# A change to a kernel

A Trainium2 kernel in raw Bass. Each change is traced through the code before it is run; then its result is given, and at the end why.

## The inputs

From the reference program:

~~~python
D_MODEL = 1024
BATCH = 1
SEQ = 512
DEPTH = 2
CHUNK = 64
Q_BLOCK = 128
HEAD_DIM = 64
HEADS_FOX = 6
HEADS_SB = 5
HEADS_DSA = 5
IDX_HEADS = 8
IDX_DIM = 64
DSA_TOPK_MAX = 256
D_FF = 4 * D_MODEL
PLE_DIM = 256
ROPE_THETA = 10000.0
LN_EPS = 1e-5
N_BRANCH = 3
NEG = -1e30
DEEPNORM_ALPHA = (2 * DEPTH) ** 0.25
DEEPNORM_BETA = (8 * DEPTH) ** -0.25
W_FOX = HEADS_FOX * HEAD_DIM
W_SB = HEADS_SB * HEAD_DIM
W_DSA = HEADS_DSA * HEAD_DIM
IN_SPLITS = (W_FOX, W_FOX, W_FOX, HEADS_FOX,
             W_SB, W_SB, W_SB,
             W_DSA, HEAD_DIM, HEAD_DIM,
             IDX_HEADS * IDX_DIM, IDX_DIM, IDX_HEADS,
             N_BRANCH * D_MODEL)
C_IN = sum(IN_SPLITS)
D_NSA = 512
D_LRU = 512
D_CONV = 512
D_MIX = D_NSA + D_LRU + D_CONV
N_HEADS = D_NSA // HEAD_DIM
N_KV = 2
N_REP = N_HEADS // N_KV
KV_W = N_KV * HEAD_DIM
L_CMP = 32
S_CMP = 16
CMP_HIDDEN = 256
L_SLC = 64
K_SEL = 16
WINDOW = 512
LRU_BLOCKS = 8
LRU_BLOCK_W = D_LRU // LRU_BLOCKS
LRU_CONV = 4
def setup_inputs(seed=0):
    out = dict(first_inputs(seed))
    for name, value in second_inputs(seed + 1).items():
        if name != "x":
            out[name + "_2"] = value
    return out
def setup_inputs(seed=0):
    import zlib
    import numpy as np
    out = dict(_drawn_inputs(seed))
    spreads = {}
    factors = {'b_forget': 2.748,
     'norm_g_2': 3.154,
     'b_gate_2': 22.011,
     'cmp_pos_2': 8.0,
     'lru_b_a_2': 25.983,
     'lru_b_i_2': 8.0,
     'conv_dw_b_2': 5.063,
     'conv_ln_g_2': 8.0,
     'conv_ln_b_2': 8.0,
     'final_g_2': 8.051,
     'lru_conv_b_2': 2.795}
    for name, (base, spread) in spreads.items():
        noise = np.random.default_rng([zlib.crc32(name.encode()), seed]).standard_normal(out[name].shape)
        drawn = base * np.exp(spread * noise) if base else spread * noise
        out[name] = __import__('jax').numpy.asarray(drawn.astype(out[name].dtype))
    for name, factor in factors.items():
        out[name] = (out[name] * factor).astype(out[name].dtype)
    return out
~~~

## The kernel

This version passes the check below. Parts that the changes do not touch are left out, as marked.

~~~python
from contextlib import ExitStack
import math
import numpy as np
import concourse.bass as bass
from concourse import mybir
F32 = mybir.dt.float32
F32R = mybir.dt.float32r
BF16 = mybir.dt.bfloat16
I32 = mybir.dt.int32
ALU = mybir.AluOpType
ACT = mybir.ActivationFunctionType
AX = mybir.AxisListType.X
P = 128
SEQ = 512
D = 1024
KT = D // P
QB = SEQ // P
HD = 64
SLOTS = 4
# ... lines 20 to 51 left out
B_CMP1 = 36
# ... lines 53 to 58 left out
CONV_K, LRU_K = 31, 4
UC_W, UP_W = CONV_K - 1 + SEQ, LRU_K - 1 + SEQ
NBLK = 31
NB2 = 2 * NBLK
RMS_EPS = 1e-6
PB_G, PB_BG, PB_BA, PB_BI, PB_LAM, PB_LCW, PB_LCB = 0, 8, 9, 13, 17, 21, 37
PB_DW, PB_DWB, PB_LNG, PB_LNB, PB_POS, PB_N = 41, 165, 169, 173, 177, 209
# ... lines 66 to 68 left out
def plan(nc, ctx):
    S = Plan()
    S.nc = nc
# ... lines 72 to 76 left out
    S.raw = [at(f"w_raw{s}", [P, W], F32, 4 * s) for s in range(SLOTS)]
    S.wh = [at(f"w_hi{s}", [P, W], F32R, 16 + 4 * s) for s in range(SLOTS)]
    S.wl = [at(f"w_lo{s}", [P, W], F32R, 32 + 4 * s) for s in range(SLOTS)]
    S.xh = at("x_hi", [P, KT * SEQ], F32R, 48)
    S.xl = at("x_lo", [P, KT * SEQ], F32R, 64)
    S.gates = at("gates", [P, 3 * KT * SEQ], F32, 80)
    S.ml = at("merged_lo", [P, KT * SEQ], F32R, 80)
    S.plep = at("ple_proj", [P, KT * SEQ], F32, 80)
    S.qkv = at("proj", [P, A_NPROJ * SEQ], F32, 96)
    S.t = at("ln_in", [P, KT * SEQ], F32, 96)
    S.yacc = at("ffn_sum", [P, KT * SEQ], F32, 96)
    S.praw = at("p_raw", [P, 2 * SEQ], F32, 112)
    S.ph = at("p_hi", [P, 2 * SEQ], F32R, 116)
    S.pl = at("p_lo", [P, 2 * SEQ], F32R, 120)
    S.r = [at(f"idx_relu{e}", [P, SEQ], F32, 96 + 2 * e) for e in range(2)]
    S.sacc = at("idx_sum", [P, 9 * P], F32, 100)
    S.nz0 = at("neg_abs", [P, SEQ], F32, 128)
    S.score = at("idx_score", [P, 9 * P], F32, 140)
    S.dmask = at("sparse_mask", [P, 9 * P], BF16, 144.5)
    S.rh = at("rhs_hi", [P, KT * SEQ], F32R, 130)
    S.rl = at("rhs_lo", [P, KT * SEQ], F32R, 146)
    S.vt = at("v_tok", [P, QB * A_NVT * P], F32, 148)
    S.otok = at("o_tok", [P, QB * D], F32, 162)
    S.mh = at("merged_hi", [P, KT * SEQ], F32R, 162)
    S.cos = at("cos", [P, SEQ], F32, 178)
    S.sin = at("sin", [P, SEQ], F32, 180)
    S.con = at("constants", [P, C_N], F32, 182)
    S.ones = at("ones", [P, P], F32, 185.75)
    S.negones = at("neg_ones", [P, P], F32, 186.25)
    S.idb = at("ident_bf", [P, P], BF16, 186.75)
    S.causb = at("causal_bf", [P, P], BF16, 187)
    S.strictb = at("strict_bf", [P, P], BF16, 187.25)
    S.chunkb = at("chunk_bf", [P, P], BF16, 187.5)
    S.wk = [at(f"work{n}", [P, SEQ], F32, WK + 2 * n) for n in range(8)]
    S.sp = at("softplus_sum", [P, 10 * P], F32, WK + 6)
    S.stk_w = at("stick_weights", [P, 10 * P], F32, WK + 11)
    S.c = at("log_f_sum", [P, SEQ], F32, WK + 16)
# ... lines 114 to 117 left out
    S.prmA = small("params_a", DEPTH * PA_N)
    S.cur = small("params_cur", PA_N)
    S.nm = [small(f"neg_max{e}", 1) for e in range(4)]
    S.rs = [small(f"row_sum{e}", 1) for e in range(4)]
    S.rinv = [small(f"row_inv{e}", 1) for e in range(2)]
    S.top = [small(f"top8_{b}", 8) for b in range(3)]
    S.tick = small("tick", 32)
    S.eps = small("ln_eps", 1)
    S.res = at("residual", [P, KT * SEQ], F32, 80)
    S.q = at("b_q", [P, 4 * SEQ], F32, 96)
    S.kv = {n: at(f"b_{n}", [P, SEQ], F32, 104 + 2 * i) for i, n in enumerate(("kc", "ks", "kw", "vc", "vs", "vw", "gl"))}
    S.vbd = at("cmp_values", [P, 2 * 4 * HD], F32, 104)
    S.vtok = {"s": at("b_vs_tok", [P, SEQ], F32, 174.75), "w": at("b_vw_tok", [P, SEQ], F32, 112)}
    S.gate = at("b_gate_tok", [P, QB * 3 * B_HEADS], F32, 116)
    S.cmx, S.csum = (at(f"cmp_{n}", [P, QB * B_HEADS], F32, 116.5 + d) for n, d in (("max", 0), ("sum", 0.25)))
    S.mnh, S.mnl = at("nsa_hi", [P, 4 * SEQ], F32R, 96), at("nsa_lo", [P, 4 * SEQ], F32R, 104)
    S.zl, S.zc, S.zn = (at(f"silu_z_{n}", [P, 4 * SEQ], F32, 118 + 8 * i) for i, n in enumerate(("lru", "conv", "nsa")))
    S.uc = at("glu_out", [P, 4 * UC_W], F32, 142)
    S.ls = at("lru_tanh", [P, 4 * SEQ], F32, 142)
    S.ot2 = at("b_o_tok", [P, QB * 512], F32, 142)
    S.cacc = at("conv_sum", [P, 4 * SEQ], F32, 150.5)
    S.up = at("lru_in", [P, 4 * UP_W], F32, 158.5)
    S.la = at("lru_log_a", [P, 4 * SEQ], F32, 158.5)
    S.xc = at("lru_conv", [P, 4 * SEQ], F32, 166.75)
    S.hkh, S.hkl = (at(f"cmp_hid_k_{n}", [P, 2 * NB2], F32R, 176.75 + d) for n, d in (("hi", 0), ("lo", 0.5)))
    S.kcb = at("cmp_keys", [P, HD], F32, 177.75)
    S.blk = [at(f"cmp_blocks_{n}", [P, 16 * NB2], F32, WK + 4 * i) for i, n in enumerate("kv")]
    S.lri, S.lrt = at("lru_i", [P, 4 * SEQ], F32, 48), at("lru_tmp", [P, 4 * SEQ], F32, 64)
    S.lnsq = [S.kv["vc"], S.kv["vw"]]
    S.hvh, S.hvl = (at(f"cmp_hid_v_{n}", [P, SEQ], F32R, WK + 2 * i) for i, n in ((1, "hi"), (2, "lo")))
    S.pos = at("positions", [P, SEQ], I32, WK + 8)
    S.prmB = at("params_b", [P, SEQ], F32, WK + 16)
    S.cmask = small("cmp_mask", QB * 32)
    S.curB = small("params_b_cur", PB_N)
    S.lam = [small(f"lam{n}", 4) for n in range(5)]
    S.rg = [small(f"gate_inv{e}", 1) for e in range(2)]
    S.eps2, S.halfpi, S.tiny = small("rms_eps", 1), small("half_pi", 1), small("tiny", 1)
    S.ps = [nc.alloc_psum_tensor(f"bank{n}", [P, SEQ], F32) for n in range(8)]
    S.X = S.ps[4:]
    def sem(name):
        return ctx.enter_context(nc.semaphore(name))
    def ring(name):
        return [sem(f"{name}{s}") for s in range(SLOTS)]
    S.raw_landed, S.hi_ready, S.lo_ready = ring("raw_landed"), ring("hi_ready"), ring("lo_ready")
    S.unit_done, S.bank_free = ring("unit_done"), ring("bank_free")
    S.sem = sem
    S.con_landed = sem("con_landed")
    S.x_ready = sem("x_ready")
    S.scaled = sem("scaled")
    S.rot_ready = sem("rot_ready")
    S.rope_done = sem("rope_done")
    S.vt_ready = sem("vt_ready")
    S.vt_done = sem("vt_done")
    S.logf_in = sem("logf_in")
    S.logf_out = sem("logf_out")
    S.idx_ready = sem("idx_ready")
    S.relu_done = sem("relu_done")
    S.idx_acc = sem("idx_acc")
    S.mask_ready = sem("mask_ready")
    S.fox_staged = sem("fox_staged")
    S.fox_aug = sem("fox_aug")
# ... lines 179 to 220 left out
    S.bvt_done = sem("bvt_done")
    S.gl_done = sem("gl_done")
# ... lines 223 to 228 left out
    S.lru_gate = sem("lru_gate")
    S.nla_ready = sem("nla_ready")
    S.s_ready = sem("s_ready")
    S.a_ready = sem("a_ready")
    S.b2_ready = sem("b2_ready")
    S.beta_ready = sem("beta_ready")
    S.lru_done = sem("lru_done")
# ... lines 236 to 241 stand in the diff
    S.cs_ready = sem("cs_ready")
    S.cexp_in = sem("cexp_in")
    S.cexp_out = sem("cexp_out")
    S.cp_ready = sem("cp_ready")
    S.cpt_ready = sem("cpt_ready")
    S.cpt_copied = sem("cpt_copied")
    S.oc_ready = sem("oc_ready")
    S.oc_done = sem("oc_done")
    S.dw_done = sem("dw_done")
    S.cl_mean = sem("cl_mean")
    S.cl_d = sem("cl_d")
    S.cl_sq = sem("cl_sq")
    S.cl_var = sem("cl_var")
# ... lines 255 to 291 left out
def pe_unit(S, pe, u, g, out, rh, rl, ready=None, n0=0):
    s = u % SLOTS
    pe.wait_ge(S.lo_ready[s], g + 1)
# ... lines 295 to 300 left out
def pe_tile(S, s, w, out, rh, rl, k, first, last, lo=0, hi=P):
    nc = S.nc
    wh, wl = (t[s][lo:hi, w * P:(w + 1) * P] for t in (S.wh, S.wl))
    xh, xl = (t[lo:hi, k * SEQ:(k + 1) * SEQ] if isinstance(k, int) else t[lo:hi, bass.ds(k * SEQ, SEQ)] for t in (rh, rl))
# ... lines 305 to 307 left out
def act_split(S, act, u, g):
    s = u % SLOTS
    act.wait_ge(S.raw_landed[s], 16 * (g + 2))
    S.nc.scalar.activation(S.wh[s][:, :], S.raw[s][:, :], ACT.Copy).then_inc(S.hi_ready[s], 1)
def sp_stream(S, sp, w_dram, groups):
    for s in range(SLOTS):
        sp.dma_start(S.raw[s][:, :], w_dram[s]).then_inc(S.raw_landed[s], 16)
    with sp.Fori(1, groups) as g:
        for s in range(SLOTS):
            sp.wait_ge(S.lo_ready[s], g)
            src = w_dram[bass.ds(g * SLOTS + s, 1), :, :].rearrange("a p n -> (a p) n")
            sp.dma_start(S.raw[s][:, :], src).then_inc(S.raw_landed[s], 16)
def pool_split(S, pool, groups):
    with pool.Fori(0, groups) as g:
        for s in range(SLOTS):
            pool.wait_ge(S.hi_ready[s], g + 1)
            S.nc.gpsimd.tensor_tensor(S.wl[s][:, :], S.raw[s][:, :], S.wh[s][:, :].bitcast(F32),
                                      ALU.subtract).then_inc(S.lo_ready[s], 1)
def attn_pe(S, pe, Z, n0, steps, ident, fill=None):
    nc = S.nc
    N = len(steps)
    def scores(n):
        if n >= 2:
            pe.wait_ge(Z.p, n0 + n - 1)
        for i, (lhsT, rhs, c, w) in enumerate(steps[n].qk):
            m = nc.tensor.matmul(S.X[n % 2][:, c:c + w], lhsT, rhs, start=(i == 0), stop=(i == len(steps[n].qk) - 1),
                                 skip_group_check=True)
# ... lines 335 to 450 left out
def stk_pe(S, pe, n0, q, k, v, fill=None):
    nc = S.nc
    def z(n):
# ... lines 454 to 456 left out
        nc.tensor.matmul(S.X[n % 2][:, 0:SEQ - i * P], k[:, i * P:(i + 1) * P], q[:, i * P:SEQ], start=True, stop=True,
                         skip_group_check=True).then_inc(S.stk_z, 1)
    z(0)
    for n, i in enumerate(reversed(range(QB))):
# ... lines 461 to 467 left out
        nc.tensor.matmul(bank[:, 0:w], S.con[:, C_TRI:C_TRI + P], S.sp[:, SB0[i]:SB0[i] + w], start=False, stop=False,
                         skip_group_check=True)
        for j in range(i + 1, QB):
            wj = SEQ - j * P
            nc.tensor.matmul(bank[:, w - wj:w], S.negones[:, :], S.sp[:, SB0[j]:SB0[j] + wj], start=False, stop=False,
                             skip_group_check=True)
        nc.tensor.matmul(bank[:, 0:P], S.idb[:, :], S.strictb[:, :], start=False, stop=True,
                         skip_group_check=True).then_inc(S.stk_c, 1)
# ... lines 476 to 495 left out
def stk_dve(S, dve, n0, h0, out, between=None):
# ... lines 497 to 512 left out
    nc.vector.tensor_copy(out, S.X[2][:, 0:QB * HD].rearrange("p (b d) -> p b d", b=QB)).then_inc(S.stk_oev, 1)
# ... lines 514 to 550 left out
def ln_dve(S, dve, n0, t):
# ... lines 552 to 554 left out
    for j in range(KT):
        nc.vector.tensor_tensor(tiles[j], tiles[j], S.X[0][:, :], ALU.subtract).then_inc(S.ln_d, 1)
# ... lines 557 to 559 left out
    for j in range(KT + 2):
        if j < KT:
            nc.vector.tensor_tensor(tiles[j], tiles[j], S.wk[3][:, :], ALU.mult).then_inc(S.ln_y, 1)
        if j >= 2:
            q = j - 2
            dve.wait_ge(S.ln_hi, n0 * KT + q + 1)
            nc.vector.tensor_tensor(seq(S.xl, q), S.wk[4 + q % 4][:, :], seq(S.xh, q).bitcast(F32),
                                    ALU.subtract).then_inc(S.x_ready, 1)
# ... lines 568 to 572 left out
def gate_fill(S, pe, L, i, first, tiles):
    for x in tiles:
# ... lines 575 to 577 left out
        if k == 0:
            pe.wait_ge(S.lo_ready[s], GA(L, u, i) + 1)
            pe.wait_ge(S.bank_free[s], GA(L, u, i) + 1)
        pe_tile(S, s, k, S.ps[s][:, :], S.xh, S.xl, k, k == 0, k == KT - 1)
        if k == KT - 1:
            S.last.then_inc(S.unit_done[s], 1)
SC0 = [None, 0, 2 * P, 5 * P]
def a_tensor(S, pe):
    nc = S.nc
    ident = S.con[:, C_ID:C_ID + P]
    with pe.Fori(0, DEPTH) as L:
        G = lambda u, i=0: L * A_GROUPS + u // SLOTS + i
        with pe.Fori(0, 6) as i:
            for u in range(SLOTS):
                pe_unit(S, pe, u, G(u, i), S.ps[u][:, :], S.xh, S.xl,
                        None if u else S.x_ready, L * 2 * KT).then_inc(S.unit_done[u], 1)
        for u in (24, 25):
            pe_unit(S, pe, u, G(u), S.ps[u % SLOTS][:, :], S.xh, S.xl).then_inc(S.unit_done[u % SLOTS], 1)
# ... lines 596 to 651 left out
        with pe.Fori(0, 2) as i:
            pe.wait_ge(S.ot_done, (L + 1) * KT)
            for jj in range(4):
                u = A_UP + jj
                s = u % SLOTS
                pe.wait_ge(S.lo_ready[s], G(u, i) + 1)
# ... lines 658 to 668 left out
                S.last.then_inc(S.unit_done[s], 1)
        for i in range(2):
            ln_mean_pe(S, pe, L * 2, S.t_ready, L * KT, S.t, i,
                       lambda j: pe_unit(S, pe, A_OUT + j, G(A_OUT + j, i), S.ps[(A_OUT + j) % SLOTS][:, :], S.mh, S.ml,
                                         None if i + j else S.merge_done, L * KT).then_inc(S.unit_done[(A_OUT + j) % SLOTS], 1))
# ... lines 674 to 678 left out
        for u in (A_PLE, A_PLE + 1):
            s = u % SLOTS
            pe.wait_ge(S.lo_ready[s], G(u) + 1)
# ... lines 682 to 688 left out
            S.last.then_inc(S.unit_done[s], 1)
        with pe.Fori(0, 4) as q:
            with pe.Fori(0, 2) as i:
                pe.wait_ge(S.bank_free[(A_PLE + 1) % SLOTS], G(A_PLE + 1) + 2)
                for u in range(A_FFN, A_FFN + SLOTS):
                    pe_unit(S, pe, u, G(u, q * 4 + i), S.ps[u % SLOTS][:, :], S.xh, S.xl,
                            None if u > A_FFN else S.x_ready, L * 2 * KT + KT).then_inc(S.unit_done[u % SLOTS], 1)
            with pe.Fori(0, 2) as i:
                for u in range(A_FFN, A_FFN + SLOTS):
                    pe_unit(S, pe, u, G(u, q * 4 + i + 2), S.ps[u % SLOTS][:, :], S.rh, S.rl,
                            None if u > A_FFN else S.ffn_h, (L * 4 + q) * KT + 2).then_inc(S.unit_done[u % SLOTS], 1)
        for i in range(2):
            ln_mean_pe(S, pe, L * 2 + 1, S.y_ready, L * KT + 2, S.yacc, i,
                       lambda j: pe_unit(S, pe, A_PG + j, G(A_PG + j, i), S.ps[(A_PG + j) % SLOTS][:, :], S.xh,
                                         S.xl).then_inc(S.unit_done[(A_PG + j) % SLOTS], 1))
        ln_pe(S, pe, L * 2 + 1)
def a_scalar(S, act, p_dram):
    nc = S.nc
    def take(u, g, out, func, **kw):
        s = u % SLOTS
        act.wait_ge(S.unit_done[s], g + 1)
        nc.scalar.activation(out, S.ps[s][:, :], func, **kw).then_inc(S.bank_free[s], 1)
        act_split(S, act, u, g)
    for s in range(SLOTS):
        act.wait_ge(S.raw_landed[s], 16)
        nc.scalar.activation(S.wh[s][:, :], S.raw[s][:, :], ACT.Copy).then_inc(S.hi_ready[s], 1)
    with act.Fori(0, DEPTH) as L:
# ... lines 716 to 774 left out
        with act.Fori(0, 2) as i:
            for jj in range(4):
# ... lines 777 to 781 left out
                act.wait_ge(S.unit_done[u % SLOTS], G(u, i) + 1)
                act_split(S, act, u, G(u, i))
        act.wait_ge(S.merge_done, (L + 1) * KT)
        act.dma_start(S.praw[:, :], p_dram[bass.ds(L, 1), :, :].rearrange("a p n -> (a p) n")).then_inc(S.p_landed, 16)
        with act.Fori(0, 2) as i:
            for u in range(A_OUT, A_OUT + SLOTS):
                act.wait_ge(S.unit_done[u % SLOTS], G(u, i) + 1)
                act_split(S, act, u, G(u, i))
        def ple_take(d):
            u = A_PLE + d
            s = u % SLOTS
            act.wait_ge(S.unit_done[s], G(u) + 1)
# ... lines 794 to 799 left out
        with act.Fori(0, 4) as q:
            with act.Fori(0, 2) as i:
                for j in range(SLOTS):
                    u = A_FFN + j
                    s, g = u % SLOTS, G(u, q * 4 + i)
                    act.wait_ge(S.unit_done[s], g + 1)
                    act.wait_ge(S.ffn_h, (L * 4 + q) * KT + i * SLOTS + j + 1)
                    nc.scalar.activation(S.wk[j % 2][:, :], S.ps[s][:, :], ACT.Relu).then_inc(S.bank_free[s], 1)
# ... lines 808 to 810 left out
            with act.Fori(0, 2) as i:
                for u in range(A_FFN, A_FFN + SLOTS):
                    g = G(u, q * 4 + i + 2)
                    act.wait_ge(S.unit_done[u % SLOTS], g + 1)
                    act_split(S, act, u, g)
        with act.Fori(0, 2) as i:
            for j in range(SLOTS):
                u = A_PG + j
                s, g = u % SLOTS, G(u, i)
                act.wait_ge(S.unit_done[s], g + 1)
                act.wait_ge(S.y_ready, L * KT + i * SLOTS + j + 1)
                nc.scalar.activation(S.wk[4 + j % 2][:, :], S.ps[s][:, :], ACT.Tanh, scale=0.5).then_inc(S.bank_free[s], 1)
# ... lines 823 to 834 left out
def a_vector(S, dve):
    nc = S.nc
    with dve.Fori(0, DEPTH) as L:
# ... lines 838 to 901 left out
        for k in range(KT):
            dve.wait_ge(S.ot_hi, L * KT + k + 1)
            nc.vector.tensor_tensor(S.rl[:, k * SEQ:(k + 1) * SEQ], S.X[k % 4][:, :],
                                    S.rh[:, k * SEQ:(k + 1) * SEQ].bitcast(F32), ALU.subtract).then_inc(S.ot_done, 1)
        with dve.Fori(0, 2) as i:
            for jj in range(4):
                u = A_UP + jj
                s = u % SLOTS
                dve.wait_ge(S.unit_done[s], G(u, i) + 1)
# ... lines 911 to 926 left out
                nc.vector.scalar_tensor_tensor(out=ml, in0=a, scalar=0.5, in1=mh.bitcast(F32), op0=ALU.mult,
                                               op1=ALU.subtract).then_inc(S.merge_done, 1)
# ... lines 929 to 931 left out
        nc.vector.tensor_tensor(S.pl[:, :], S.praw[:, :], S.ph[:, :].bitcast(F32), ALU.subtract).then_inc(S.p_ready, 1)
        with dve.Fori(0, 2) as i:
            for j in range(SLOTS):
                u = A_OUT + j
                s = u % SLOTS
                dve.wait_ge(S.unit_done[s], G(u, i) + 1)
                t = cols(S.t, i * SLOTS + j)
                nc.vector.scalar_tensor_tensor(out=t, in0=cols(S.xh, i * SLOTS + j).bitcast(F32), scalar=ALPHA,
                                               in1=S.ps[s][:, :], op0=ALU.mult, op1=ALU.add).then_inc(S.bank_free[s], 1)
# ... lines 941 to 949 left out
        with dve.Fori(0, 4) as q:
            with dve.Fori(0, 2) as i:
                for j in range(SLOTS):
# ... lines 953 to 956 left out
                    nc.vector.tensor_tensor(cols(S.rl, i * SLOTS + j), h, cols(S.rh, i * SLOTS + j).bitcast(F32),
                                            ALU.subtract).then_inc(S.ffn_h, 1)
            with dve.Fori(0, 2) as i:
                for j in range(SLOTS):
                    u = A_FFN + j
                    s = u % SLOTS
                    dve.wait_ge(S.unit_done[s], G(u, q * 4 + i + 2) + 1)
                    y = cols(S.yacc, i * SLOTS + j)
                    nc.vector.tensor_tensor(y, y, S.ps[s][:, :], ALU.add).then_inc(S.bank_free[s], 1)
# ... lines 966 to 977 left out
def GB(L, u, i=0):
    return DEPTH * A_GROUPS + L * B_GROUPS + u // SLOTS + i
def seq(t, j):
    return t[:, j * SEQ:(j + 1) * SEQ]
# ... lines 982 to 993 left out
def rms_act(S, act, n0):
    rms_root(S, act, n0)
    for j in range(KT):
        act.wait_ge(S.rms_y, n0 * KT + j + 1)
        S.nc.scalar.activation(seq(S.xh, j), S.wk[4 + j % 4][:, :], ACT.Copy).then_inc(S.rms_hi, 1)
def rms_dve(S, dve, n0):
# ... lines 1000 to 1003 left out
    for j in range(KT + 2):
# ... lines 1005 to 1007 left out
        if j >= 2:
            q = j - 2
            dve.wait_ge(S.rms_hi, n0 * KT + q + 1)
            nc.vector.tensor_tensor(seq(S.xl, q), S.wk[4 + q % 4][:, :], seq(S.xh, q).bitcast(F32),
                                    ALU.subtract).then_inc(S.x_ready, 1)
            dve.drain()
PARTNER = (0, 2, 3, 0)
def pairs_pe(S, pe, L, u, rh, rl, k0, ready=None, n0=0):
    s = u % SLOTS
    pe.wait_ge(S.lo_ready[s], GB(L, u) + 1)
    pe.wait_ge(S.bank_free[s], GB(L, u) + 1)
    if u == B_OUTN + 3:
        pe.wait_ge(S.bank_free[0], GB(L, B_OUTN) + 2)
# ... lines 1021 to 1025 left out
    S.last.then_inc(S.unit_done[s], 1)
# ... lines 1027 to 1046 left out
def out_fill(S, pe, L, i, n):
# ... lines 1048 to 1050 left out
    if k == 0:
        pe.wait_ge(S.lo_ready[j], g + 1)
# ... lines 1053 to 1057 left out
    if k == KT - 1:
        S.last.then_inc(S.unit_done[j], 1)
def out_add(S, dve, L, i, j):
    dve.wait_ge(S.unit_done[j], GB(L, B_OUTL, i) + 1)
# ... lines 1062 to 1067 left out
def b_tensor(S, pe):
    nc = S.nc
    ident = S.con[:, C_ID:C_ID + P]
    for j in range(KT):
        rms_pe(S, pe, 0, j)
    with pe.Fori(0, DEPTH) as L:
        with pe.Fori(0, 5) as i:
            for u in range(SLOTS):
                pe_unit(S, pe, u, GB(L, u, i), S.ps[u][:, :], S.xh, S.xl, None if u else S.x_ready,
                        KT * (1 + 2 * DEPTH) + L * KT).then_inc(S.unit_done[u], 1)
        for u in range(20, B_ZL):
            pe_unit(S, pe, u, GB(L, u), S.ps[u % SLOTS][:, :], S.xh, S.xl).then_inc(S.unit_done[u % SLOTS], 1)
        for x in range(12):
            if x == 0:
                pe.wait_ge(S.bank_free[B_G % SLOTS], GB(L, B_G) + 2)
            if x == 2:
                pe.wait_ge(S.bvt_done, L * 2 + 1)
            if x < 3:
                for t in range(QB):
                    m = nc.tensor.transpose(S.X[2 + x % 2][:, t * P:(t + 1) * P],
                                            S.kv[("vs", "vw", "gl")[x]][:, t * P:(t + 1) * P], ident)
                m.then_inc(S.bvt_ready, 1)
            if x == 8:
                pe.wait_ge(S.bank_free[(B_Q + 3) % SLOTS], GB(L, B_Q + 3) + 2)
# ... lines 1092 to 1097 left out
            pe_unit(S, pe, u, GB(L, u), S.ps[u % SLOTS][:, :], S.xh, S.xl).then_inc(S.unit_done[u % SLOTS], 1)
        s = B_BD % SLOTS
        for u in range(B_BD - SLOTS, B_BD):
            pe.wait_ge(S.bank_free[u % SLOTS], GB(L, u) + 2)
        pe.wait_ge(S.lo_ready[s], GB(L, B_BD) + 1)
        pe.wait_ge(S.xc_split, L + 1)
        for t in range(4):
            if t >= 2:
                pe.wait_ge(S.lru_gate, L * 4 + t - 1)
            for d in range(2):
                pe_tile(S, s, 2 * t + d, S.ps[2 * (t % 2) + d][:, :], S.xh, S.xl, t, True, True)
            S.last.then_inc(S.lru_ready if t < 3 else S.unit_done[s], 1)
# ... lines 1110 to 1140 stand in the diff
        pe.wait_ge(S.gl_done, L + 1)
        pe.wait_ge(S.hid_split, L * 2 + 1)
        for m in range(2):
# ... lines 1144 to 1151 stand in the diff
        for g in range(2):
            for m in range(2):
# ... lines 1154 to 1160 stand in the diff
        for b in range(QB):
            for t in range(B_REP):
                o = S.X[b // 2][:, (b % 2) * 256:(b % 2 + 1) * 256].rearrange("p (g t n) -> p g t n", g=2, t=B_REP)[:, :, t, :]
                mm = nc.tensor.matmul(o, S.q[:, t * SEQ + b * P:t * SEQ + (b + 1) * P],
                                      S.kcb[:, :].rearrange("p (g n) -> p g n", g=2), start=True, stop=True, skip_group_check=True)
            if b % 2:
                mm.then_inc(S.cs_ready, 1)
        pe.wait_ge(S.vbd_ready, L + 1)
        for h in range(2):
            pe.wait_ge(S.cp_ready, L * 2 + h + 1)
            for k in range(4):
                mm = nc.tensor.transpose(S.X[2 + h][:, k * P:(k + 1) * P], S.wk[4 + h][:, k * P:(k + 1) * P], ident)
            mm.then_inc(S.cpt_ready, 1)
        for b in range(QB):
# ... lines 1175 to 1177 left out
            for g in range(2):
                c = ((b % 2) * 2 + g) * P
                mm = nc.tensor.matmul(S.X[b % 2][:, g * 256:(g + 1) * 256], S.wk[6 + b // 2][:, c:c + P],
                                      S.vbd[:, g * 256:(g + 1) * 256], start=True, stop=True, skip_group_check=True)
            mm.then_inc(S.oc_ready, 1)
# ... lines 1183 to 1193 left out
        for k in range(4):
            for b in range(QB):
                mm = nc.tensor.transpose(S.X[k][:, b * P:(b + 1) * P], S.ot2[:, b * 512 + k * P:b * 512 + (k + 1) * P], ident)
            mm.then_inc(S.bt_ready, 1)
# ... lines 1198 to 1204 left out
def b_scalar(S, act, T):
    nc = S.nc
    def take(L, u, i, out, func, **kw):
        s = u % SLOTS
        act.wait_ge(S.unit_done[s], GB(L, u, i) + 1)
        nc.scalar.activation(out, S.ps[s][:, :], func, **kw).then_inc(S.bank_free[s], 1)
        act_split(S, act, u, GB(L, u, i))
    def used(L, u, i=0):
        act.wait_ge(S.unit_done[u % SLOTS], GB(L, u, i) + 1)
        act_split(S, act, u, GB(L, u, i))
# ... lines 1215 to 1217 left out
    with act.Fori(0, DEPTH) as L:
        rms_act(S, act, L)
        act.wait_ge(S.x_ready, KT * (2 + 2 * DEPTH) + L * KT)
        act.dma_start(S.pos[:, :], T["pos"].to_broadcast([P, SEQ])).then_inc(S.pb_landed, 16)
# ... lines 1222 to 1241 left out
        def cut_blocks(kv, name):
            for g in range(2):
                for l2 in range(2):
                    src = S.kv[name][64 * g:64 * g + 64, :]
                    o = S.blk[kv][64 * l2:64 * l2 + 64, :].rearrange("p (a g n) -> p a g n", a=16, g=2)[:, :, g, :]
                    for half in range(2):
                        i = src[:, 16 * half:16 * half + 16 * NBLK].rearrange("p (n a l) -> p a n l", a=8, l=2)[:, :, :, l2]
                        m = nc.scalar.activation(o[:, 8 * half:8 * half + 8, :], i, ACT.Copy)
            m.then_inc(S.blk_raw[kv], 1)
        for x in range(12):
            z = (S.zl, S.zc, S.zn)[x // 4]
            take(L, B_ZL + x, 0, seq(z, x % 4), ACT.Silu)
            if x < 2:
                act.wait_ge(S.bvt_ready, L * 3 + x + 1)
                nc.scalar.activation(S.vtok["sw"[x]][:, :], S.X[2 + x][:, :], ACT.Copy).then_inc(S.bvt_done, 1)
# ... lines 1257 to 1261 left out
        for t in range(4):
            if t < 3:
                act.wait_ge(S.lru_ready, L * 3 + t + 1)
            else:
                act.wait_ge(S.unit_done[B_BD % SLOTS], GB(L, B_BD) + 1)
            nc.scalar.activation(seq(S.la, t), S.ps[2 * (t % 2)][:, :], ACT.Tanh, scale=0.5, bias=S.curB[:, PB_BA + t:PB_BA + t + 1])
            nc.scalar.activation(seq(S.lri, t), S.ps[2 * (t % 2) + 1][:, :], ACT.Tanh, scale=0.5,
# ... lines 1269 to 1286 stand in the diff
        nc.scalar.activation(S.la[:, :], S.la[:, :], ACT.Exp, scale=-1.0).then_inc(S.a_ready, 1)
        used(L, B_CMP2)
        used(L, B_CMP2 + 1)
        act.wait_ge(S.cl_var, L * 4 + 4)
        nc.scalar.activation(S.wk[3][:, :], S.ps[1][:, :], ACT.Sqrt, scale=2.0, bias=S.eps2[:, :]).then_inc(S.cl_std, 1)
        act.wait_ge(S.b2_ready, L + 1)
        nc.scalar.activation(S.ls[:, :], S.ls[:, :], ACT.Sqrt, bias=S.tiny[:, :]).then_inc(S.beta_ready, 1)
# ... lines 1294 to 1296 left out
        for t in range(4):
            act.wait_ge(S.cl_y, L * 4 + t + 1)
            nc.scalar.activation(seq(S.cacc, t), seq(S.cacc, t), ACT.Silu)
            act.drain()
            nc.scalar.activation(seq(S.xh, 4 + t), seq(S.cacc, t), ACT.Copy).then_inc(S.cl_hi, 1)
# ... lines 1302 to 1304 left out
        used(L, B_PW2)
        used(L, B_PW2 + 1)
        for t in range(4):
            act.wait_ge(S.mc_y, L * 4 + t + 1)
            nc.scalar.activation(seq(S.xh, 4 + t), seq(S.zc, t), ACT.Copy).then_inc(S.mc_hi, 1)
        with act.Fori(0, 2) as i:
# ... lines 1311 to 1374 left out
def b_vector(S, dve):
    nc = S.nc
    col = lambda c: S.curB[:, c:c + 1]
    stt = nc.vector.scalar_tensor_tensor
# ... lines 1379 to 1383 left out
    with dve.Fori(0, DEPTH) as L:
# ... lines 1385 to 1389 left out
        half = S.curB[:, PB_BG:PB_LAM]
        nc.vector.tensor_scalar(half, half, 0.5, None, ALU.mult)
        lam = S.curB[:, PB_LAM:PB_LAM + 4]
        stt(out=S.lam[0][:, :], in0=lam, scalar=-1.0, in1=lam, op0=ALU.mult, op1=ALU.min).then_inc(S.lam_in, 1)
# ... lines 1394 to 1396 left out
        for j in range(4):
            u = B_GB + j
            dve.wait_ge(S.bank_free[u % SLOTS], GB(L, u) + 2)
            t = S.uc[:, j * UC_W + CONV_K - 1:(j + 1) * UC_W]
            stt(out=t, in0=S.wk[6 + j % 2][:, :], scalar=1.0, in1=t, op0=ALU.add, op1=ALU.mult).then_inc(S.glu_done, 1)
        for k in range(LRU_K):
            for t in range(4):
                src, o, w = S.up[:, t * UP_W + k:t * UP_W + k + SEQ], seq(S.xc, t), col(PB_LCW + t * LRU_K + k)
                if k == 0:
                    dve.wait_ge(S.bank_free[t], GB(L, B_U + t) + 2)
                    nc.vector.tensor_scalar(o, src, w, col(PB_LCB + t), ALU.mult, ALU.add)
                else:
                    stt(out=o, in0=src, scalar=w, in1=o, op0=ALU.mult, op1=ALU.add)
            dve.drain()
        for t in range(4):
# ... lines 1412 to 1422 stand in the diff
                                ALU.add, ALU.mult).then_inc(S.gl_done, 1)
        dve.wait_ge(S.tab_ready, L + 1)
        for n, t in enumerate(rope_tiles(S)):
            a, b = S.wk[4 + n % 2][:, :], S.wk[6 + n % 2][:, :]
            nc.vector.tensor_tensor(a, t, S.cos[:, :], ALU.mult)
            dve.wait_ge(S.b_rot_ready, L * NROPE + n + 1)
            nc.vector.tensor_tensor(b, S.X[n % 2][:, :], S.sin[:, :], ALU.mult)
            dve.drain()
            nc.vector.tensor_tensor(t, a, b, ALU.add).then_inc(S.b_rope_done, 1)
        x4h, x4l = S.xh[:, 0:4 * SEQ], S.xl[:, 0:4 * SEQ]
        dve.wait_ge(S.unit_done[(B_BD - 1) % SLOTS], GB(L, B_BD - 1) + 1)
        nc.vector.tensor_copy(x4h, S.xc[:, :]).then_inc(S.dw_done, 1)
        dve.drain()
        nc.vector.tensor_tensor(x4l, S.xc[:, :], x4h.bitcast(F32), ALU.subtract).then_inc(S.xc_split, 1)
        for kv in range(2):
            dve.wait_ge(S.blk_raw[kv], L + 1)
            t = S.blk[kv][:, :].rearrange("p (a n) -> p a n", a=16)
            pos = S.curB[:, PB_POS + 16 * kv:PB_POS + 16 * kv + 16]
            c = (4 + 2 * kv) * SEQ
            bh, bl = S.xh[:, c:c + 16 * NB2], S.xl[:, c:c + 16 * NB2]
            nc.vector.tensor_tensor(t, t, pos.unsqueeze(2).to_broadcast([P, 16, NB2]), ALU.add)
            dve.drain()
            nc.vector.tensor_copy(bh, S.blk[kv][:, :])
            dve.drain()
            nc.vector.tensor_tensor(bl, S.blk[kv][:, :], bh.bitcast(F32), ALU.subtract).then_inc(S.blk_ready, 1)
        dve.wait_ge(S.lru_gate, L * 4 + 4)
        free_bank(S, dve, B_BD)
        for t in range(4):
            m = nc.vector.tensor_scalar(seq(S.la, t), seq(S.la, t), 1.0, col(PB_LAM + t), ALU.add, ALU.mult)
        m.then_inc(S.nla_ready, 1)
        stt(out=S.lri[:, :], in0=S.lri[:, :], scalar=1.0, in1=S.xc[:, :], op0=ALU.add, op1=ALU.mult)
        nc.vector.memset(S.kcb[:, :], 0.0)
# ... lines 1455 to 1474 stand in the diff
                for i in range(4):
                    m = nc.vector.tensor_tensor(rep(S.hvl, i), one(i), rep(S.hvh, i).bitcast(F32), ALU.subtract)
                m.then_inc(S.hid_split, 1)
        split_hidden(0)
        dve.wait_ge(S.cl_mean, L + 1)
        for t in range(4):
            stt(out=seq(S.cacc, t), in0=S.ps[0][:, :], scalar=-2.0, in1=seq(S.cacc, t), op0=ALU.mult, op1=ALU.add).then_inc(S.cl_d, 1)
        split_hidden(1)
# ... lines 1483 to 1489 stand in the diff
        dve.drain()
        nc.vector.reciprocal(S.lrt[:, :], S.lrt[:, :])
        dve.drain()
        stt(out=S.ls[:, :], in0=S.ls[:, :], scalar=2.0, in1=S.lrt[:, :], op0=ALU.mult, op1=ALU.mult).then_inc(S.b2_ready, 1)
        dve.wait_ge(S.unit_done[(B_CMP2 + 1) % SLOTS], GB(L, B_CMP2 + 1) + 1)
# ... lines 1495 to 1501 stand in the diff
        for h in range(2):
            dve.wait_ge(S.cs_ready, L * 2 + h + 1)
            p4 = S.wk[4 + h][:, :].rearrange("p (b t n) -> p b t n", b=2, t=B_HEADS)
            p3 = S.wk[4 + h][:, :].rearrange("p (r n) -> p r n", n=32)
            mask = S.cmask[:, 64 * h:64 * h + 64].rearrange("p (b n) -> p b n", b=2).unsqueeze(2).to_broadcast([P, 2, B_HEADS, 32])
            mx = S.cmx[:, 16 * h:16 * h + 16]
            nc.vector.tensor_tensor(p4, S.X[h][:, :].rearrange("p (b t n) -> p b t n", b=2, t=B_HEADS), mask, ALU.add)
# ... lines 1509 to 1513 left out
            nc.vector.tensor_tensor(p3, p3, mx.unsqueeze(2).to_broadcast([P, 16, 32]), ALU.subtract).then_inc(S.cexp_in, 1)
# ... lines 1515 to 1517 left out
        for t in range(4):
            nc.vector.tensor_tensor(seq(S.cacc, t), seq(S.cacc, t), S.wk[3][:, :], ALU.mult)
        dve.drain()
        for t in range(4):
            nc.vector.tensor_scalar(seq(S.cacc, t), seq(S.cacc, t), col(PB_LNG + t), col(PB_LNB + t),
                                    ALU.mult, ALU.add).then_inc(S.cl_y, 1)
        dve.wait_ge(S.beta_ready, L + 1)
        stt(out=S.lri[:, :], in0=S.lri[:, :], scalar=0.5, in1=S.ls[:, :], op0=ALU.mult, op1=ALU.mult)
# ... lines 1526 to 1530 left out
        for h in range(2):
# ... lines 1532 to 1543 left out
            nc.vector.tensor_tensor(p3, p3, sm.unsqueeze(2).to_broadcast([P, 16, 32]), ALU.mult).then_inc(S.cp_ready, 1)
# ... lines 1545 to 1548 left out
        nc.vector.tensor_tensor(x4l, S.la[:, :], x4h.bitcast(F32), ALU.subtract).then_inc(S.lru_done, 1)
# ... lines 1550 to 1552 left out
        for t in range(4):
            dve.wait_ge(S.cl_hi, L * 4 + t + 1)
            nc.vector.tensor_tensor(seq(S.xl, 4 + t), seq(S.cacc, t), seq(S.xh, 4 + t).bitcast(F32), ALU.subtract).then_inc(S.un_ready, 1)
        for d in range(2):
            u = B_PW2 + d
            s = u % SLOTS
            dve.wait_ge(S.unit_done[s], GB(L, u) + 1)
            nc.vector.tensor_tensor(seq(S.zc, 2 * d), seq(S.zc, 2 * d), S.ps[s][:, :], ALU.mult).then_inc(S.mc_y, 1)
# ... lines 1561 to 1563 left out
        for t in range(4):
            dve.wait_ge(S.mc_hi, L * 4 + t + 1)
            nc.vector.tensor_tensor(seq(S.xl, 4 + t), seq(S.zc, t), seq(S.xh, 4 + t).bitcast(F32), ALU.subtract).then_inc(S.mc_ready, 1)
# ... lines 1567 to 1578 left out
        for k in range(4):
            dve.wait_ge(S.mn_hi, L * 4 + k + 1)
            nc.vector.tensor_tensor(seq(S.mnl, k), seq(S.zn, k), seq(S.mnh, k).bitcast(F32), ALU.subtract).then_inc(S.mn_ready, 1)
        for j in range(4):
            s = (B_OUTN + j) % SLOTS
            dve.wait_ge(S.unit_done[s], GB(L, B_OUTN + j) + 1)
            nc.vector.tensor_tensor(seq(S.res, 2 * j), seq(S.res, 2 * j), S.ps[s][:, :], ALU.add).then_inc(S.res_ready, 1)
# ... lines 1586 to 1600 left out
def setup_vector(S, dve):
# ... lines 1602 to 1615 left out
    for k in range(KT):
        nc.vector.tensor_tensor(S.xl[:, k * SEQ:(k + 1) * SEQ], S.t[:, k * SEQ:(k + 1) * SEQ],
                                S.xh[:, k * SEQ:(k + 1) * SEQ].bitcast(F32), ALU.subtract).then_inc(S.x_ready, 1)
# ... lines 1619 to 1650 left out
def unit_of(w):
    return w.reshape(KT, P, P).transpose(1, 0, 2).reshape(P, KT * P)
def units_of(w):
    return [unit_of(w[:, c:c + P]) for c in range(0, w.shape[1], P)]
def units_a(a, l):
# ... lines 1656 to 1659 left out
    zero = lambda n: np.zeros((D, n), w.dtype)
# ... lines 1661 to 1666 left out
    ffn = [m for q in range(4) for m in units_of(fin[:, q * D:(q + 1) * D]) + units_of(fout[q * D:(q + 1) * D])]
    ple = np.asarray(a["w_ple"][l]).reshape(2, P, 2, 4, P).transpose(2, 1, 3, 0, 4).reshape(2, P, KT * P)
# ... lines 1669 to 1672 left out
def units_b(a, l):
    w = np.asarray(a["w_in_2"][l])
    sizes = (512, 128, 128, 128, 128, 128, 128, 24, 512, 512, 512, 512, 512, 512)
    at = np.cumsum((0,) + sizes)
    q, kc, vc, ks, vs, kw, vw, gl, zn, ul, zl, ga, gb, zc = (w[:, at[n]:at[n + 1]] for n in range(14))
    q = q.reshape(D, 2, B_REP, HD).transpose(0, 2, 1, 3).reshape(D, 512)
    gl = np.concatenate([gl, np.zeros((D, P - 24), w.dtype)], axis=1)
    plain = units_of(np.concatenate([ga, gb, ul, kc, ks, kw, vc, vs, vw, gl, q, zl, zc, zn], axis=1))
    bd = np.zeros((KT, P, P), w.dtype)
    for t in range(4):
        for d, name in enumerate(("lru_w_a_2", "lru_w_i_2")):
# ... lines 1684 to 1690 stand in the diff
    def pairs(m):
        return [np.concatenate([unit4(m[:, c + o * P:c + (o + 1) * P]) for o in range(2)], axis=1)
                for c in range(0, m.shape[1], 2 * P)]
    def unit4(m):
        return m.reshape(4, P, P).transpose(1, 0, 2).reshape(P, 4 * P)
    wo = np.asarray(a["w_out_2"][l])
    all_ = (plain + [bd.transpose(1, 0, 2).reshape(P, KT * P)] + c1 + [unit_of(c2[0]), unit_of(c2[1])]
            + pairs(np.asarray(a["conv_w_pw2_2"][l])) + pairs(wo[512:1024]) + pairs(wo[1024:]) + pairs(wo[:512]))
    assert len(all_) == B_UNITS
    return all_
def params_b(a):
    out = np.zeros((P, SEQ), np.float32)
    def tiles(v, n):
        return np.asarray(v).reshape(n, P).T
    for l in range(DEPTH):
# ... lines 1706 to 1711 left out
        c[:, PB_LCW:PB_LCW + 16] = np.asarray(a["lru_conv_w_2"][l]).reshape(LRU_K, 4, P).transpose(2, 1, 0).reshape(P, -1)
        c[:, PB_DW:PB_DW + 4 * CONV_K] = np.asarray(a["conv_dw_w_2"][l]).reshape(CONV_K, 4, P).transpose(2, 1, 0).reshape(P, -1)
# ... lines 1714 to 1721 left out
def constants():
# ... lines 1723 to 1725 left out
    half, same = HD // 2, i // HD == j // HD
# ... lines 1727 to 1770 left out
~~~

## The check

Each version is built for the chip and then run in the instruction-level simulator with its race detector on. The run must end, and the outputs must be finite and agree with the reference within bounds. A version can fail by a data race, a semaphore race, a deadlock, NaN or inf, wrong values, a read of memory that it has not written, or a refusal by the build. The simulator fills memory that was never written with NaN and refuses most reads of bytes that still belong to an earlier tile.

## Change 1, to the kernel above

~~~diff
--- before.py
+++ after.py
@@ -236,6 +236,7 @@
     S.blk_raw = [sem(f"blk_raw_{n}") for n in "kv"]
     S.blk_ready = sem("blk_ready")
     S.hid_act = sem("hid_act")
+    S.hid_turned = sem("hid_turned")
     S.hid_split = sem("hid_split")
     S.kcb_ready = sem("kcb_ready")
     S.vbd_ready = sem("vbd_ready")
@@ -1110,31 +1111,32 @@
         pe.wait_ge(S.b_rope_done, (L + 1) * NROPE)
         for kv in range(2):
             pe.wait_ge(S.blk_ready, L * 2 + kv + 1)
+            for q in range(4):
+                u = B_CMP1 + 4 * kv + q
+                s = u % SLOTS
+                pe.wait_ge(S.lo_ready[s], GB(L, u) + 1)
+                for k in range(4):
+                    lp = 4 * q + k
+                    c = (4 + 2 * kv) * SEQ + lp * NB2
+                    wh, wl = (t[s][:, k * 256:(k + 1) * 256] for t in (S.wh, S.wl))
+                    bh, bl = (t[:, c:c + NB2] for t in (S.xh, S.xl))
+                    out = S.X[kv][0:NB2, 0:256]
+                    nc.tensor.matmul(out, bh, wh, start=(lp == 0), stop=False)
+                    nc.tensor.matmul(out, bl, wh, start=False, stop=False)
+                    mm = nc.tensor.matmul(out, bh, wl, start=False, stop=(lp == 15))
+                mm.then_inc(S.unit_done[s], 1)
+        pe.wait_ge(S.lru_gate, L * 4 + 4)
+        for t in range(4):
+            mm = nc.tensor.matmul(S.ps[0][:, :], S.ones[:, :], seq(S.cacc, t), start=(t == 0), stop=(t == 3))
+        mm.then_inc(S.cl_mean, 1)
+        pe.wait_ge(S.bvt_done, L * 2 + 2)
+        pe.wait_ge(S.gl_done, L + 1)
+        for kv in range(2):
+            pe.wait_ge(S.hid_act, L * 2 + kv + 1)
             for m in range(2):
-                for half in range(2):
-                    u = B_CMP1 + 4 * kv + 2 * m + half
-                    s = u % SLOTS
-                    pe.wait_ge(S.lo_ready[s], GB(L, u) + 1)
-                    out = S.X[kv][:, m * HD:m * HD + NB2]
-                    for k in range(KT):
-                        lp = half * KT + k
-                        c = (4 + 2 * kv) * SEQ + lp * NB2
-                        wh, wl = (t[s][:, k * P:(k + 1) * P] for t in (S.wh, S.wl))
-                        bh, bl = (t[:, c:c + NB2] for t in (S.xh, S.xl))
-                        nc.tensor.matmul(out, wh, bh, start=(lp == 0), stop=False, skip_group_check=True)
-                        nc.tensor.matmul(out, wh, bl, start=False, stop=False, skip_group_check=True)
-                        mm = nc.tensor.matmul(out, wl, bh, start=False, stop=(lp == 15), skip_group_check=True)
-                    mm.then_inc(S.unit_done[s], 1)
-            if kv == 0:
-                pe.wait_ge(S.lru_gate, L * 4 + 4)
-                for t in range(4):
-                    mm = nc.tensor.matmul(S.ps[0][:, :], S.ones[:, :], seq(S.cacc, t), start=(t == 0), stop=(t == 3))
-                mm.then_inc(S.cl_mean, 1)
-            else:
-                for t in range(4):
-                    pe.wait_ge(S.cl_sq, L * 4 + t + 1)
-                    nc.tensor.matmul(S.ps[1][:, :], S.ones[:, :], S.lnsq[t % 2][:, :], start=(t == 0),
-                                     stop=(t == 3)).then_inc(S.cl_var, 1)
+                mm = nc.tensor.transpose(S.X[2 + kv][:, m * HD:m * HD + NB2],
+                                         S.wk[0][0:NB2, kv * 256 + m * P:kv * 256 + (m + 1) * P], ident[0:NB2, 0:NB2])
+            mm.then_inc(S.hid_turned, 1)
         s = B_CMP2 % SLOTS
         pe.wait_ge(S.lo_ready[s], GB(L, B_CMP2) + 1)
         pe.wait_ge(S.bvt_done, L * 2 + 2)
@@ -1144,8 +1146,12 @@
             wh, wl = (t[s][:, m * P:(m + 1) * P] for t in (S.wh, S.wl))
             bh, bl = (t[:, m * NB2:(m + 1) * NB2] for t in (S.hkh, S.hkl))
             for i, (a, b) in enumerate(((wh, bh), (wh, bl), (wl, bh))):
-                mm = nc.tensor.matmul(S.X[2][:, 0:NB2], a, b, start=(m == 0 and i == 0), stop=(m == 1 and i == 2))
+                mm = nc.tensor.matmul(S.X[2][:, P:P + NB2], a, b, start=(m == 0 and i == 0), stop=(m == 1 and i == 2),
+                                      skip_group_check=True)
         mm.then_inc(S.unit_done[s], 1)
+        for t in range(4):
+            pe.wait_ge(S.cl_sq, L * 4 + t + 1)
+            nc.tensor.matmul(S.ps[1][:, :], S.ones[:, :], S.lnsq[t % 2][:, :], start=(t == 0), stop=(t == 3)).then_inc(S.cl_var, 1)
         s = (B_CMP2 + 1) % SLOTS
         pe.wait_ge(S.lo_ready[s], GB(L, B_CMP2 + 1) + 1)
         pe.wait_ge(S.hid_split, L * 2 + 2)
@@ -1154,7 +1160,7 @@
                 wh, wl = (t[s][:, m * P:m * P + HD] for t in (S.wh, S.wl))
                 bh, bl = (t[:, (2 * m + g) * P:(2 * m + g + 1) * P] for t in (S.hvh, S.hvl))
                 for i, (a, b) in enumerate(((bh, wh), (bh, wl), (bl, wh))):
-                    mm = nc.tensor.matmul(S.X[3][:, g * HD:(g + 1) * HD], a, b, start=(m == 0 and i == 0),
+                    mm = nc.tensor.matmul(S.X[3][:, P + g * HD:P + (g + 1) * HD], a, b, start=(m == 0 and i == 0),
                                           stop=(m == 1 and i == 2), skip_group_check=True)
         mm.then_inc(S.unit_done[s], 1)
         pe.wait_ge(S.kcb_ready, L + 1)
@@ -1269,18 +1275,17 @@
                                  bias=S.curB[:, PB_BI + t:PB_BI + t + 1]).then_inc(S.lru_gate, 1)
         used(L, B_BD)
         def hidden(kv):
+            act.wait_ge(S.unit_done[(B_CMP1 + 3) % SLOTS], GB(L, B_CMP1 + 4 * kv + 3) + 1)
+            nc.scalar.activation(S.wk[0][0:NB2, kv * 256:(kv + 1) * 256], S.X[kv][0:NB2, 0:256], ACT.Silu).then_inc(S.hid_act, 1)
+        for kv in range(2):
+            hidden(kv)
             for u in range(4):
                 used(L, B_CMP1 + 4 * kv + u)
-            nc.scalar.activation(S.wk[0][:, kv * 2 * HD:kv * 2 * HD + 2 * NB2].rearrange("p (m n) -> p m n", m=2),
-                                 S.X[kv][:, 0:2 * HD].rearrange("p (m n) -> p m n", m=2)[:, :, 0:NB2],
-                                 ACT.Silu).then_inc(S.hid_act, 1)
-        hidden(0)
         for t in range(4):
             act.wait_ge(S.cl_d, L * 4 + t + 1)
             if t >= 2:
                 act.wait_ge(S.cl_var, L * 4 + t - 1)
             nc.scalar.activation(S.lnsq[t % 2][:, :], seq(S.cacc, t), ACT.Square).then_inc(S.cl_sq, 1)
-        hidden(1)
         act.wait_ge(S.nla_ready, L + 1)
         nc.scalar.activation(S.ls[:, :], S.la[:, :], ACT.Tanh).then_inc(S.s_ready, 1)
         act.drain()
@@ -1412,11 +1417,12 @@
             nc.vector.tensor_scalar(seq(S.cacc, t), S.uc[:, t * UC_W:t * UC_W + SEQ], col(PB_DW + t * CONV_K), col(PB_DWB + t),
                                     ALU.mult, ALU.add)
         dve.drain()
-        with dve.Fori(1, CONV_K) as k:
-            for t in range(4):
-                stt(out=seq(S.cacc, t), in0=S.uc[:, bass.ds(k + t * UC_W, SEQ)], scalar=S.curB[:, bass.ds(k + (PB_DW + t * CONV_K), 1)],
-                    in1=seq(S.cacc, t), op0=ALU.mult, op1=ALU.add)
-            dve.drain()
+        with dve.Fori(0, (CONV_K - 1) // 3) as i:
+            for k in range(1, 4):
+                for t in range(4):
+                    stt(out=seq(S.cacc, t), in0=S.uc[:, bass.ds(i * 3 + (k + t * UC_W), SEQ)],
+                        scalar=S.curB[:, bass.ds(i * 3 + (k + PB_DW + t * CONV_K), 1)], in1=seq(S.cacc, t), op0=ALU.mult, op1=ALU.add)
+                dve.drain()
         dve.wait_ge(S.bvt_ready, L * 3 + 3)
         nc.vector.tensor_scalar(S.gate[:, :].rearrange("p (b c) -> p b c", b=QB),
                                 S.X[2][:, :].rearrange("p (b c) -> p b c", b=QB)[:, :, 0:3 * B_HEADS], 1.0, 0.5,
@@ -1455,20 +1461,21 @@
         nc.vector.memset(S.vbd[:, :], 0.0)
         dve.drain()
         def split_hidden(kv):
-            dve.wait_ge(S.hid_act, L * 2 + kv + 1)
+            dve.wait_ge(S.hid_turned, L * 2 + kv + 1)
             for u in range(4):
                 free_bank(S, dve, B_CMP1 + 4 * kv + u)
-            h = S.wk[0][:, kv * 2 * HD:kv * 2 * HD + 2 * NB2]
+            h = S.X[2 + kv][:, 0:2 * HD].rearrange("p (m n) -> p m n", m=2)[:, :, 0:NB2]
             if kv == 0:
-                nc.vector.tensor_copy(S.hkh[:, :], h)
+                hh, hl = (t[:, :].rearrange("p (m n) -> p m n", m=2) for t in (S.hkh, S.hkl))
+                nc.vector.tensor_copy(hh, h)
                 dve.drain()
-                nc.vector.tensor_tensor(S.hkl[:, :], h, S.hkh[:, :].bitcast(F32), ALU.subtract).then_inc(S.hid_split, 1)
+                nc.vector.tensor_tensor(hl, h, hh.bitcast(F32), ALU.subtract).then_inc(S.hid_split, 1)
             else:
                 nc.vector.memset(S.hvh[:, :].bitcast(F32), 0.0)
                 nc.vector.memset(S.hvl[:, :].bitcast(F32), 0.0)
                 dve.drain()
                 rep = lambda x, i: x[:, i * P:(i + 1) * P].rearrange("p (j n) -> p j n", j=4)[:, :, 0:NBLK]
-                one = lambda i: h[:, i * NBLK:(i + 1) * NBLK].unsqueeze(1).to_broadcast([P, 4, NBLK])
+                one = lambda i: h[:, i // 2, (i % 2) * NBLK:(i % 2 + 1) * NBLK].unsqueeze(1).to_broadcast([P, 4, NBLK])
                 for i in range(4):
                     nc.vector.tensor_copy(rep(S.hvh, i), one(i))
                 dve.drain()
@@ -1483,7 +1490,7 @@
         dve.wait_ge(S.unit_done[B_CMP2 % SLOTS], GB(L, B_CMP2) + 1)
         for g in range(2):
             m = nc.vector.tensor_copy(S.kcb[64 * g:64 * g + 64, 32 * g:32 * g + NBLK],
-                                      S.X[2][64 * g:64 * g + 64, g * NBLK:(g + 1) * NBLK])
+                                      S.X[2][64 * g:64 * g + 64, P + g * NBLK:P + (g + 1) * NBLK])
         m.then_inc(S.kcb_ready, 1)
         dve.wait_ge(S.s_ready, L + 1)
         nc.vector.tensor_scalar(S.lrt[:, :], S.ls[:, :], 1.0, None, ALU.add)
@@ -1495,7 +1502,7 @@
         for g in range(2):
             for t in range(4):
                 m = nc.vector.tensor_copy(S.vbd[32 * t:32 * t + 32, (4 * g + t) * HD:(4 * g + t + 1) * HD],
-                                          S.X[3][32 * t:32 * t + 32, g * HD:(g + 1) * HD])
+                                          S.X[3][32 * t:32 * t + 32, P + g * HD:P + (g + 1) * HD])
         m.then_inc(S.vbd_ready, 1)
         free_bank(S, dve, B_CMP2)
         free_bank(S, dve, B_CMP2 + 1)
@@ -1684,7 +1691,7 @@
             for e in range(2):
                 bd[2 * t + d, 64 * e:64 * e + 64, 64 * e:64 * e + 64] = np.asarray(a[name])[l, 2 * t + e]
     w1, w2 = np.asarray(a["cmp_w1_2"][l]), np.asarray(a["cmp_w2_2"][l])
-    c1 = [unit_of(w1[kv, h * D:(h + 1) * D, m * P:(m + 1) * P]) for kv in range(2) for m in range(2) for h in range(2)]
+    c1 = [w1[kv, q * 4 * P:(q + 1) * 4 * P].reshape(4, P, 256).transpose(1, 0, 2).reshape(P, KT * P) for kv in range(2) for q in range(4)]
     c2 = np.zeros((2, D, P), w.dtype)
     c2[0, 0:256] = np.concatenate([w2[0], w2[0]], axis=1)
     c2[1, 0:256, 0:HD] = w2[1]
~~~

### Trace

1. The diff, hunk by hunk.
 - Plan: a new semaphore `hid_turned`.
 - `b_tensor`, CMP1: the operand roles swap. `out = S.X[kv][0:NB2, 0:256]`, the blocks are stationary, the weights move, and there are four units `q` per `kv`. `cl_mean` moves behind both `kv`. New transposes go from `wk[0]` to `S.X[2 + kv]`, with `hid_turned`.
 - CMP2 key output moves to `S.X[2][:, P:P + NB2]`; the `cl_var` matmuls move after it.
 - CMP2 value output moves to columns from `P` of `S.X[3]`.
 - `b_scalar`: `hidden` waits on slot 3 and writes `wk[0][0:62, kv*256...]`; both calls precede the squares.
 - `b_vector`: the conv loop is unrolled by 3.
 - `split_hidden` reads `S.X[2 + kv]` after `hid_turned`.
 - The `kcb` and `vbd` copies read from column `P`.
 - Host: `c1` is repacked.

2. Weight layout. A new unit is `w1[kv, q*512:(q+1)*512]` as (4,128,256), then (128,4,256), then (128,1024). Slice `k*256:(k+1)*256` holds rows `(4q+k)*128 + p` and all 256 hidden columns. The old unit gave rows `half*1024 + k*128 + p`, which is `lp*128 + p`. With `lp = 4*q + k`: q=0,k=0 is lp 0; q=1,k=3 is lp 7; q=3,k=3 is lp 15. Block slices start at `c + lp*62`, last 15*62 = 930 to 992 = 16*62, the width DVE writes. There are still eight units, in kv-then-q order, as PE consumes them. Closed.

3. Is the swapped matmul legal and right? The stationary operand is [128,62], the moving one [128,256], the output 62 partitions by 1024 bytes, inside one bank. Both operands are F32R, in SBUF, from partition 0. There are 48 matmuls per `kv`, and only lp 0's first has `start=True`. The PSUM page of the Trainium skill says that this clears the bank over the written quadrants, here partitions 0-63, and that later ones accumulate. Bank `X[kv]` has no other group open meanwhile; `cl_mean` goes to `ps[0]`. The sum bh·wh + bl·wh + bh·wl is the same triple. Closed.

4. Does the ACT read start early? `hidden(kv)` waits `unit_done[(36+3)%4 = 3]` to `GB(L, 39 + 4*kv) + 1`. For kv=0 that is group 9, for kv=1 group 10. The skill states that matmuls complete in program order, so slot 3's last unit covers slots 0-2. Could the wait for kv=1 be met by kv=0? No, the target is one higher. `X[0]` is read here, and what PE writes for kv=1 is `X[1]`, which is another bank.

5. Does the weight supply still move? `used(36..39)` after `hidden(0)` splits units 40..43; PE needs them only for kv=1. `hidden(1)` then waits for unit 43, and `used(40..43)` splits 44..47, before any `cl_d` wait. So CMP2's `lo_ready` depends on nothing later on ACT.

6. Whose bytes are under `wk[0]`? `blk[0]` starts at WK and holds 3968 bytes, so it covers `wk[0]`. DVE's last read of `blk[0]` increments `blk_ready`, PE waits `L*2 + 1` before CMP1, and ACT writes only after `unit_done`. That is a chain. `hvh` and `hvl` lie at WK+2 and WK+4, outside `wk[0]`. Per kv, columns 0:256 and 256:512 fill the 512 columns. PE reads `wk[0][0:NB2, ...]` after `hid_act` at `L*2 + kv + 1`; rows 62 and up are never read. A later rewriter on DVE follows `hid_turned`; one on ACT after `b2_ready` follows `split_hidden(1)`.

7. Transposes. The input is [62,128], the identity `ident[0:62, 0:62]`, the output [128,62] in F32 at columns 0:62 and 64:126 of `X[2+kv]`. All 128 partitions get written. Are those banks free? They last held the `vs`, `vw` and `gl` transposes. `bvt_done` at `L*2 + 2` covers both ACT copies and `gl_done` at `L + 1` the DVE read; both waits stand just before the loop. DVE may read `X[2]` while kv=1 writes `X[3]`, again different banks.

8. CMP2 in the same banks. The key matmul with `start=True` writes `X[2]` columns 128:190 while DVE might still be reading columns 0:126, a bank conflict if unordered. The retained line `pe.wait_ge(S.hid_split, L * 2 + 1)` precedes it, and that increment sits on DVE's last read of `h`. For values, `hid_split` at `L * 2 + 2` precedes, and its increment is on the last of the four subtracts, which also read `X[3]`. Clearing bits leaves data intact. The g=0 value group has finished before g=1's `start` clears the bank. Closed.

9. `split_hidden` operands. `h` is [P,2,62] at stride 64. `hh` and `hl` view the 124 columns as [P,2,62], so column m*62+n, which the key matmul reads as `m * NB2`. The subtract has one PSUM input and one SBUF input. `one(i)` reads m = i//2, g = i%2, columns of width 31, equal to the old `i*31` slice and matching `2*m + g` in the value matmul. Drains stand between writes and reads. The copies into `kcb` and `vbd` read `P + g*NBLK` and `P + g*HD`, as PE writes.

10. Deadlock in the moved waits. PE: CMP1, `lru_gate`, `cl_mean`, transposes, `hid_split` 1, key matmul, `cl_sq`/`cl_var`, `hid_split` 2, value matmul. DVE: `hid_turned` 1, `hid_split` 1, `cl_mean`, `cl_d` four times, `hid_turned` 2, `hid_split` 2, unit 44, `s_ready`. ACT: both `hidden`, then `cl_d`, squares with `cl_var` waits at t=2 and 3, then `nla_ready`, `s_ready`. `hid_split` 1 needs only `hid_turned` 1, given before PE's first blocking wait on DVE. `cl_d` needs `cl_mean`, given earlier. At t=2 ACT needs `cl_var` 1, which PE gives after `cl_sq` 1 and the key matmul. `used(B_CMP2 + 1)` waits for the value matmul, which needs `hid_split` 2, reachable after `cl_d`. No cycle.

11. Are `ps[0]`, `ps[1]` and `xh` still safe? `lru_gate` at `L*4+4` precedes `cl_mean` and `cl_var`, so ACT's gate reads are over. PE reads `xh` columns from 2048 in CMP1; ACT rewrites them at `cl_hi`, after `cl_y`, which depends on `cl_var` 4, later on PE than CMP1. `lnsq` tiles are reused only after `cl_var`, and `cl_sq` guards the reads. `cacc` was written by DVE before `xc_split`, on which PE has waited. The body of `free_bank` is left out; its calls still follow the units, through `hid_turned`.

12. Conv loop. `Fori(0, 10)`: i=0 gives taps 1,2,3; i=5 gives 16,17,18; i=9 gives 28,29,30. Offsets `i*3 + (k + t*UC_W)` end at 30 + 3*542 + 512 = 2168 = 4*542, the tile's end. The coefficient index agrees. A drain follows each tap, so the accumulate into `cacc` never reads an unfinished write. The 24 dynamic offsets per trip use the expression form `g * SLOTS + s` already in the code; the Trainium skill does not say how many the build can hold.

13. Weighing. Indices, layouts and waits close. The riskiest access is the key matmul sharing bank `X[2]` with the transposed hidden data that DVE reads; `pe.wait_ge(S.hid_split, L * 2 + 1)` closes it. What remains is a build limit on the narrow stationary operand or the extra dynamic offsets, with no printed line pointing to a refusal. The forecast is that the version passes.

Verdict before the run: it passes the check (chance of passing: 86 in 100).

### Result

The version passed the check.

## Why change 1 passed

A near version deadlocked:

~~~text
DeadlockException: Deadlock detected!
simulate(): machine quiescent with 50 timeline(s) still parked — deadlock:
  core 0 I-249: parked on SemWait { wait: SyncWait { sync_type: semaphore, id: 104, ant_name: Some("hi_ready0"), wait_mode: sem_ge_reg, wait_value: None, wait_reg: Some("Pool_tmp_246") }, receive_overhead_ns: 35 }
  core 0 I-3412: parked on SemWait { wait: SyncWait { sync_type: semaphore, id: 108, ant_name: Some("lo_ready0"), wait_mode: sem_ge_reg, wait_value: None, wait_reg: Some("PE_tmp_3409") }, receive_overhead_ns: 29 }
[cut]
~~~

From that version to this one:

~~~diff
--- before.py
+++ after.py
@@ -1278,8 +1278,8 @@
             act.wait_ge(S.unit_done[(B_CMP1 + 3) % SLOTS], GB(L, B_CMP1 + 4 * kv + 3) + 1)
             nc.scalar.activation(S.wk[0][0:NB2, kv * 256:(kv + 1) * 256], S.X[kv][0:NB2, 0:256], ACT.Silu).then_inc(S.hid_act, 1)
-        hidden(0)
-        hidden(1)
-        for u in range(8):
-            used(L, B_CMP1 + u)
+        for kv in range(2):
+            hidden(kv)
+            for u in range(4):
+                used(L, B_CMP1 + 4 * kv + u)
         for t in range(4):
             act.wait_ge(S.cl_d, L * 4 + t + 1)
~~~

The risky place is the ring of four weight slots. CMP1 uses eight units, four per `kv`, and `sp_stream` refills a slot only after the slot's previous `lo_ready`, which needs `hi_ready` from `act_split`. `act_split` for units 40 to 43 produces the split weights of units 44 to 47, and the one for 36 to 39 produces those of 40 to 43.

`hidden(1)` waits on `unit_done` of unit 43, which PE reaches only after `lo_ready` for units 40 to 43. The line `used(L, B_CMP1 + 4 * kv + u)` inside `for kv in range(2)` issues the splits for 40 to 43 between `hidden(0)` and `hidden(1)`, so that wait can be met.

The near version called `hidden(0)`, `hidden(1)`, and only then the eight `used`. ACT waits there for unit 43; PE waits for the `lo_ready` of unit 40, in slot 0; Pool waits for `hi_ready` in slot 0, which ACT would issue later. The message fits: one instruction is parked on `hi_ready0` with a Pool register and one on `lo_ready0` with a PE register. The printed part does not show ACT's wait; that leg is read from the order of ACT's calls in the diff. The rule comes from the code: ACT runs its own stream in order and produces what PE needs next.

On a chip. No chip run of this version is shown, and a pass in the simulator leaves that open.

The trace in hindsight. The forecast was right. Step 5 decided it: `used(36..39)` stands between the two `hidden` calls and feeds units 40 to 43. Steps 4 and 8 name the right guards for the shared banks. Step 6's "a later rewriter" of `wk[0]` names no particular write, and step 11 leaves `free_bank` unread, its body being left out. Step 13 calls the `X[2]` sharing the riskiest access; the near version broke in the ring that step 5 had closed. The doubts left open, the 62-column stationary operand and the dynamic offsets, are settled for the build and simulator only. Step 12's 24 dynamic offsets per trip are right: 3 taps by 4 tiles by 2 `bass.ds` operands. One statement is false: step 10's "given before PE's first blocking wait on DVE", since PE waits on DVE's `blk_ready` and `gl_done` before it gives the first `hid_turned`. DVE gives both before `split_hidden(0)`, so step 10's conclusion of no cycle still holds.

To carry over. When a consumer's wait is moved ahead of the calls that refill a slot ring, check that the waited unit lies no further ahead than the refills already issued on that same engine.
